# A change to a kernel

A Trainium2 kernel in Tile. Each change is traced through the code before it is run; then its result is given, and at the end why.

## The inputs

From the reference program:

~~~python
D_MODEL = 1024
BATCH = 1
SEQ = 512
DEPTH = 2
GRID_W = 64
ROPE_THETA = 10000.0
Q_BLOCK = 128
CHUNK = 128
LN_EPS = 1e-5
A_HEADS = 4
A_QK_DIM = 32
A_V_DIM = 64
A_WIDTH = A_HEADS * A_V_DIM
B_HEADS = 8
B_KV_HEADS = 2
B_HEAD_DIM = 64
B_GROUP = B_HEADS // B_KV_HEADS
B_WIDTH = B_HEADS * B_HEAD_DIM
C_GROUPS = 4
C_GROUP_DIM = 64
C_WIDTH = C_GROUPS * C_GROUP_DIM
MIX_WIDTH = A_WIDTH + B_WIDTH + C_WIDTH
A_QK_COLS = A_HEADS * 2 * A_QK_DIM
B_KV_COLS = B_KV_HEADS * B_HEAD_DIM
IN_SPLITS = (A_QK_COLS, A_QK_COLS, A_WIDTH, B_WIDTH, B_KV_COLS, B_KV_COLS, C_WIDTH, C_WIDTH)
IN_COLS = sum(IN_SPLITS)
IN_OFFSETS = tuple(int(o) for o in np.cumsum(IN_SPLITS)[:-1])
FFN_HIDDEN = -(-8 * D_MODEL // (3 * 256)) * 256
DEEPNORM_ALPHA = (2 * DEPTH) ** 0.25
DEEPNORM_BETA = (8 * DEPTH) ** -0.25
kernel_name = 'hymba_style_diffattn_gqa_axial_gmlp_deepnorm_encoder'
_drawn_inputs = setup_inputs
def setup_inputs(seed: int = 0) -> dict:
    key = jax.random.key(seed)
    ks = jax.random.split(key, 20)
    nrm = jax.random.normal
    f32 = jnp.float32
    def gain(k, shape):
        return 1.0 + 0.02 * nrm(k, shape, f32)
    def bias(k, shape):
        return 0.02 * nrm(k, shape, f32)
    return {
        'x': nrm(ks[0], (BATCH, SEQ, D_MODEL), f32),
        'w_in': nrm(ks[1], (DEPTH, D_MODEL, IN_COLS), f32) * D_MODEL ** -0.5,
        'w_out': nrm(ks[2], (DEPTH, MIX_WIDTH, D_MODEL), f32) * (MIX_WIDTH ** -0.5 * DEEPNORM_BETA),
        'lam_qk': 0.1 * nrm(ks[3], (DEPTH, 4, A_QK_DIM), f32),
        'a_subln_g': gain(ks[4], (DEPTH, A_V_DIM)),
        'b_q_norm_g': gain(ks[5], (DEPTH, B_HEAD_DIM)),
        'b_k_norm_g': gain(ks[6], (DEPTH, B_HEAD_DIM)),
        'c_ln_g': gain(ks[7], (DEPTH, C_WIDTH)),
        'c_ln_b': bias(ks[8], (DEPTH, C_WIDTH)),
        'c_w_s': nrm(ks[9], (DEPTH, C_GROUPS, CHUNK, CHUNK), f32) * CHUNK ** -0.5,
        'c_b_s': gain(ks[10], (DEPTH, C_GROUPS, CHUNK)),
        'ln1_g': gain(ks[11], (DEPTH, D_MODEL)),
        'ln1_b': bias(ks[12], (DEPTH, D_MODEL)),
        'w_gate': nrm(ks[13], (DEPTH, D_MODEL, FFN_HIDDEN), f32) * D_MODEL ** -0.5,
        'w_up': nrm(ks[14], (DEPTH, D_MODEL, FFN_HIDDEN), f32) * D_MODEL ** -0.5,
        'w_down': nrm(ks[15], (DEPTH, FFN_HIDDEN, D_MODEL), f32) * (FFN_HIDDEN ** -0.5 * DEEPNORM_BETA),
        'ln2_g': gain(ks[16], (DEPTH, D_MODEL)),
        'ln2_b': bias(ks[17], (DEPTH, D_MODEL)),
    }
def setup_inputs(seed=0):
    import zlib
    import numpy as np
    out = dict(_drawn_inputs(seed))
    spreads = {}
    factors = {'lam_qk': 4.083,
     'a_subln_g': 8.0,
     'b_q_norm_g': 8.0,
     'b_k_norm_g': 8.0,
     'c_ln_g': 8.0,
     'c_ln_b': 8.0,
     'c_b_s': 8.0}
    for name, (base, spread) in spreads.items():
        noise = np.random.default_rng([zlib.crc32(name.encode()), seed]).standard_normal(out[name].shape)
        drawn = base * np.exp(spread * noise) if base else spread * noise
        out[name] = __import__('jax').numpy.asarray(drawn.astype(out[name].dtype))
    for name, factor in factors.items():
        out[name] = (out[name] * factor).astype(out[name].dtype)
    return out
~~~

## The kernel

This version passes the check below. Parts that the changes do not touch are left out, as marked.

~~~python
import itertools
import math
import numpy as np
import concourse.bacc as bacc
import concourse.bass as bass
import concourse.tile as tile
from concourse import mybir
from concourse.bass_utils import run_bass_kernel_spmd
from concourse.masks import make_identity
F32 = mybir.dt.float32
F32R = mybir.dt.float32r
AF = mybir.ActivationFunctionType
ALU = mybir.AluOpType
AX = mybir.AxisListType
PSUM = bass.MemoryType.PSUM
P = 128
D = 1024
T = 512
NT = T // P
DEPTH = 2
FFN = 2816
NF = FFN // P
KD = D // P
EPS = 1e-5
ALPHA = (2 * DEPTH) ** 0.25
LAT = {"c out": 1.6, "c": 1.05, "rope_a": 2.23, "split": 3.7, "turned": 0.61, "mix": 1.69, "rope_k": 4.08, "rope_q": 16.38, "split_k": 45.7, "soft_a": 2.05, "soft_b": 2.99, "copy": 1.27, "norm_a": 4.33, "put": 0.72, "ln": 4.93}
RATE = {"rank0": 3.09, "rank1": 2.96, "rank2": 0.16, "rank3": 4.47, "rank4": 4.88, "rank5": 32.35, "rankpv": 2.01, "rankev": 0, "rankx": 0, "a": 2.42, "a1": 2.34, "b": 0.12}
KNOBS = {"pin": 0, "pool1": 2, "pool2": 0, "pool3": 0, "poolac": 0, "poolbb": 1, "da": 2, "db": 3, "t2": 1, "rsb": 1, "ntail": 6, "qm": 1, "sb": 1, "cb": 0, "actdiv": 0, "kdup": 1, "splitq": 0, "splitk": 0, "ropet": 1, "aorder": 0}
def POOLED(key):
    if key[0] == "out":
        return KNOBS["poolbb" if key[2] >= 4 else "poolac"]
    return key[0] == "in" and key[2] > 0 and KNOBS[f"pool{key[2]}"]
def r(ap):
    return ap.bitcast(F32R)
PRI = {"conv1": 147, "conv2": 0, "conv3": 41, "convac": 16, "convbb": 42, "convgu": -17, "convdn": 101, "conv0": 0, "rope_a": -331, "rope_k": -159, "rope_q": 0, "split_a": 0, "turn_a": 44, "kev": -553, "qev": -61, "soft_a": -5, "turn_p": 12, "pv_a": 3, "norm_a": -255, "soft_b": -10, "turn_pb": 0, "pv_b": 5, "ln": -474, "turn_x": 33, "res": -402, "evac_c": 19, "mixc": 17, "tabs": 26}
class pri:
    tc = None
    def __init__(self, name):
        self.n = PRI[name]
    def __enter__(self):
        pri.tc.cur_priority += self.n
    def __exit__(self, *a):
        pri.tc.cur_priority -= self.n
class Flow:
    def __init__(self, nc, tc):
        self.nc, self.tc = nc, tc
        pri.tc = tc
        self.now = 0.0
        self.events = {}
        self.procs = []
    def pin(self, ins):
        if KNOBS["pin"]:
            self.tc.keep_in_program_order(ins)
    def matmul(self, out, lhs, rhs, cost, **kw):
        self.pin(self.nc.tensor.matmul(out, lhs, rhs, **kw))
        self.now += cost
    def transpose(self, out, src, ident):
        self.pin(self.nc.tensor.transpose(out, src, ident))
        self.now += 0.107
    def mark(self, name, delay=0.0):
        self.events[name] = self.now + delay
    def add(self, gen, rank):
        self.procs.append([rank, gen, self.now])
        self.procs.sort(key=lambda p: p[0])
    def start(self, p):
        t = p[2]
        return self.events.get(t, math.inf) if isinstance(t, str) else t
    def run(self):
        while self.procs:
            t = min(self.start(p) for p in self.procs)
            assert t < math.inf, [p[2] for p in self.procs]
            self.now = max(self.now, t)
            p = next(p for p in self.procs if self.start(p) <= self.now)
            try:
                w = next(p[1])
                p[2] = w if isinstance(w, str) else self.now + w
            except StopIteration:
                self.procs.remove(p)
class Trunk:
    def __init__(self, nc, tc, dram, pool, psum):
        self.nc, self.tc, self.d, self.pool = nc, tc, dram, pool
        self.flow = Flow(nc, tc)
        sb = lambda name, n: pool.tile([P, n], F32, name=name)
        self.X = sb("X", NT * D).rearrange("p (t d) -> p t d", t=NT)
        self.XT = sb("XT", 2 * KD * T)
        self.xT = [self.XT[:, i * KD * T:(i + 1) * KD * T].rearrange("p (k t) -> p k t", k=KD) for i in range(2)]
        self.GB = sb("GB", 2 * D)
        self.nring, self.nraw = 8, 2
        RING = sb("RING", self.nring * 1024)
        self.ring = [RING[:, i * 1024:(i + 1) * 1024] for i in range(self.nring)]
        RAW = sb("RAW", self.nraw * 1024)
        self.raw = [RAW[:, i * 1024:(i + 1) * 1024] for i in range(self.nraw)]
        self.rawi = 0
        self.ident = sb("ident", P)
        self.tabs = sb("tabs", 4 * NT * 64)
        self.st = st = sb("st", 480)
        self.banks = [psum.tile([P, T], F32, name=f"bank{i}") for i in range(8)]
        make_identity(nc, self.ident)
        nc.vector.memset(st, -0.5)
        self.mhalf = st[:, 0:8]
        tab = self.tabs.rearrange("p (a t d) -> p a t d", a=4, t=NT)
        self.cosA, self.sinA, self.cosB, self.sinB = (tab[:, i] for i in range(4))
    def region(self, tag, name, n):
        return self.pool.tile([P, n], F32, tag=tag, name=name)
    def start_layer(self, l):
        rope = self.region("r1a", f"rope{l}", 2048).rearrange("p (i t) -> p i t", i=4)
        self.t1, self.t2, self.sq = [rope[:, 0], rope[:, 1]], rope[:, 2], rope[:, 3]
        self.nat = self.region("r1b", f"nat{l}", 2048)
        self.qkA = [self.region(f"qk{i}", f"qkA{i}{l}", 4096).rearrange("p (a m t) -> p a m t", a=2, m=4) for i in range(2)]
        self.early = []
        for tag, n in (("r0", 4), ("kT", 2), ("va", 2)):
            t = self.region(tag, f"early{tag}{l}", n * 1024)
            self.early += [t[:, i * 1024:(i + 1) * 1024] for i in range(n)]
        we = self.region("we", f"we{l}", 6144)
        self.E = we[:, 4096:6144]
# ... lines 116 to 121 left out
    def start_mix_a(self, l):
        self.mixAC = self.region("r0", f"mixAC{l}", 4096).rearrange("p (h k t) -> p h k t", h=2, k=4)
        self.kT = self.region("kT", f"kT{l}", 2048).rearrange("p (a t) -> p a t", a=4)
        va = self.region("va", f"va{l}", 2048)
        self.V = va[:, 0:1536].rearrange("p (t d) -> p t d", t=NT)
        self.oT = va[:, 1536:2048]
    def start_q_b(self, l):
        self.qTB = self.region("qk0", f"qTB{l}", 4096).rearrange("p (h t) -> p h t", h=8)
    def start_mix_b(self, l):
        self.mixB = [self.region(t, f"mixB{t}{l}", 2048).rearrange("p (k t) -> p k t", k=4) for t in ("r1a", "r1b")]
    def start_ffn(self, l):
        slots = []
        for tag, n in (("r0", 4096), ("r1a", 2048), ("r1b", 2048), ("qk0", 4096), ("qk1", 4096), ("kT", 2048), ("we", 6144)):
            t = self.region(tag, f"ffn{tag}{l}", n)
            slots += [t[:, i * 1024:(i + 1) * 1024] for i in range(n // 1024)]
        self.hT, self.extra = slots[:NF], slots[NF:]
        self.SG = self.region("va", f"sg{l}", 2048)
    def mix(self, kk):
        if kk < 4:
            return [self.mixAC[:, i, kk] for i in range(2)]
        return [self.mixB[i][:, kk - 4] for i in range(2)]
    def mm(self, out, lhs, rhs, start, stop):
        lh, ll = r(lhs[0]), r(lhs[1])
        rh, rl = r(rhs[0]), r(rhs[1])
        cost = 0.216 * rhs[0].shape[-1] / T
        self.flow.matmul(out, lh, rh, cost, start=start, stop=False)
        self.flow.matmul(out, lh, rl, cost, start=False, stop=False)
        self.flow.matmul(out, ll, rh, cost, start=False, stop=stop)
    def put(self, dst, src, low=None):
        nc = self.nc
        nc.scalar.copy(out=r(dst[0]), in_=src)
        (low or nc.vector).tensor_tensor(out=r(dst[1]), in0=src, in1=dst[0], op=ALU.subtract)
    def load(self, src, slots, raw=None, on_pool=False):
        nc = self.nc
        hi, lo = slots
        if raw is None:
            raw = self.raw[self.rawi % self.nraw]
            self.rawi += 1
        nc.sync.dma_start(out=raw, in_=src)
        if on_pool == 2:
            nc.scalar.copy(out=r(hi), in_=raw)
            for e, half in ((nc.vector, slice(0, 512)), (nc.gpsimd, slice(512, 1024))):
                e.tensor_tensor(out=r(lo[:, half]), in0=raw[:, half], in1=hi[:, half], op=ALU.subtract)
        else:
            self.put([hi, lo], raw, nc.gpsimd if on_pool else nc.vector)
        return [hi, lo]
def build(nc, tc, d, ctx_pools):
    pool, psum = ctx_pools
    k = Trunk(nc, tc, d, pool, psum)
    NS = 2
    X, xT, B, st, ident = k.X, k.xT, k.banks, k.st, k.ident
    ACT, DVE, POOL, SYNC = nc.scalar, nc.vector, nc.gpsimd, nc.sync
    F = PE = k.flow
    KEEP = 64
    stp = [KEEP]
    def small(n):
        if stp[0] + n > st.shape[1]:
            stp[0] = KEEP
        a = st[:, stp[0]:stp[0] + n]
        stp[0] += n
        return a
    def rsqrt(out, src, n):
        POOL.tensor_tensor(out=out, in0=src, in1=k.mhalf[:, 0:n], op=ALU.pow)
    order = []
    for l in range(DEPTH):
        for p in (1, 0, 2, 3):
            for i in range(4):
                order.append(("in", l, p, i))
        for i in range(8):
            order.append(("out", l, i))
        for j in range(NF):
            order.append(("gu", l, j, 0))
            order.append(("gu", l, j, 1))
        for j in range(NF):
            order.append(("dn", l, j))
    src = {}
    for key in order:
        if key[0] == "in":
            src[key] = d["w_in"][key[1], key[2], key[3]]
        elif key[0] == "out":
            src[key] = d["w_out"][key[1], key[2]]
        elif key[0] == "gu":
            src[key] = d["w_gu"][key[1], key[2], key[3]]
        else:
            src[key] = d["w_dn"][key[1], key[2]]
    free = list(k.ring)
    held = {}
    nxt = [0]
    spare, xfree, efree = [], [], []
    def prefetch():
        while nxt[0] < len(order):
            key = order[nxt[0]]
            pool_ = spare if key[0] == "dn" and len(spare) >= NS else free
            if key[0] == "out" and key[2] < 4:
                pool_ = xfree
            elif key[0] == "in" and key[2] == 0:
                pool_ = efree
            if len(pool_) < NS:
                break
            nxt[0] += 1
            s = [pool_.pop(0) for _ in range(NS)]
            with pri("conv" + (str(key[2]) if key[0] == "in" else ("ac" if key[2] < 4 else "bb") if key[0] == "out" else key[0])):
                held[key] = (k.load(src[key], s, on_pool=POOLED(key)), s, pool_)
    def need(key):
        if key not in held:
            prefetch()
        return held[key][0]
    def done(key):
        _, s, pool_ = held.pop(key)
        if pool_ is spare or pool_ is free:
            pool_.extend(s)
        prefetch()
    def residual(tb, cols, bank, scale, stats):
        xs = X[:, tb, cols]
        if scale is None:
            DVE.tensor_tensor(out=xs, in0=xs, in1=bank, op=ALU.add)
        else:
            DVE.scalar_tensor_tensor(out=xs, in0=xs, scalar=scale, in1=bank, op0=ALU.mult, op1=ALU.add)
        if stats is not None:
            DVE.bn_stats(out=stats, in_=xs)
    def layer_norm(tb, stats, parts=(slice(0, D),)):
        mv = small(2)
        DVE.bn_aggr(out=mv, in_=stats)
        ve = small(1)
        DVE.tensor_scalar_add(out=ve, in0=mv[:, 1:2], scalar1=EPS)
        rs = small(1)
        rsqrt(rs, ve, 1)
        for cols in parts:
            xs, g, b = X[:, tb, cols], k.GB[:, cols], k.GB[:, D + cols.start:D + cols.stop]
            DVE.scalar_tensor_tensor(out=xs, in0=xs, scalar=mv[:, 0:1], in1=g, op0=ALU.subtract, op1=ALU.mult)
            DVE.scalar_tensor_tensor(out=xs, in0=xs, scalar=rs, in1=b, op0=ALU.mult, op1=ALU.add)
            if len(parts) > 1:
                SYNC.dma_start(out=d["out"][tb * P:(tb + 1) * P, cols], in_=xs)
    halves = [slice(0, T), slice(T, D)]
    def load_gb(l, which):
        SYNC.dma_start(out=k.GB[:, 0:D], in_=d[f"ln{which}_g"][l:l + 1, :].broadcast_to([P, D]))
        SYNC.dma_start(out=k.GB[:, D:2 * D], in_=d[f"ln{which}_b"][l:l + 1, :].broadcast_to([P, D]))
# ... lines 259 to 263 left out
    for c in range(KD):
        raw = k.Wall[:, c * T:(c + 1) * T]
        SYNC.dma_start(out=raw, in_=d["xT"][c])
        k.put([x[:, c] for x in xT], raw)
        key = ("in", 0, 1, c // 2)
        half = slice(c % 2 * T, (c % 2 + 1) * T)
        if c % 2 == 0:
            s = [free.pop(0) for _ in range(NS)]
            held[key] = (s, s, free)
            nxt[0] += 1
        raw = raws[c // 2][:, half]
        SYNC.dma_start(out=raw, in_=src[key][:, half])
        k.put([a[:, half] for a in s], raw)
    SYNC.dma_start(out=k.tabs, in_=d["tabs"])
    prefetch()
    def transposes(out, src):
        for c in range(4):
            PE.transpose(out[:, c * P:(c + 1) * P], src(c), ident)
    def split(hi, lo, src, on_pool):
        ACT.copy(out=r(hi), in_=src)
        (POOL if on_pool else DVE).tensor_tensor(out=r(lo), in0=src, in1=hi, op=ALU.subtract)
    tb_ = ((3, 4, 5, 6), (3, 4), (3, 4, 7))[KNOBS['t2']]
    turn_banks, score_banks, prob_banks = (itertools.cycle(B[i] for i in b) for b in (tb_, ((5, 6, 7), (5, 6, 7, 2))[0], (3, 4)))
    def layer(l):
        lam_init = 0.8 - 0.6 * math.exp(-0.3 * l)
        ev = lambda *a: " ".join(str(x) for x in (l,) + a)
        G = k.GB
# ... lines 291 to 298 left out
        SYNC.dma_start(out=wsT, in_=d["c_w_sT"][l])
        SYNC.dma_start(out=clg, in_=d["c_ln_g"][l:l + 1, :].broadcast_to([P, 256]))
        SYNC.dma_start(out=clb, in_=d["c_ln_b"][l:l + 1, :].broadcast_to([P, 256]))
        SYNC.dma_start(out=gq, in_=d["b_q_norm_g"][l:l + 1, :].broadcast_to([P, 64]))
        SYNC.dma_start(out=gk, in_=d["b_k_norm_g"][l:l + 1, :].broadcast_to([P, 64]))
        SYNC.dma_start(out=gsub, in_=d["a_subln_g"][l])
        SYNC.dma_start(out=lamq, in_=d["lam_qk"][l:l + 1, :].broadcast_to([P, 128]))
        SYNC.dma_start(out=bs_, in_=d["c_b_sT"][l])
        E, W = k.E, k.W
        lam = {}
        def lambda_sums():
            pr = small(64)
            lq4 = lamq.rearrange("p (a b c) -> p a b c", a=2, b=2)
            pv = pr.rearrange("p (a c) -> p a c", a=2)
            DVE.tensor_tensor(out=pv, in0=lq4[:, :, 0], in1=lq4[:, :, 1], op=ALU.mult)
            lam["sm"] = st[:, 8:10]
            DVE.tensor_reduce(out=lam["sm"], in_=pv, op=ALU.add, axis=AX.X)
        def lambda_exp():
            le = small(2)
            ACT.activation(out=le, in_=lam["sm"], func=AF.Exp)
            lam["nl"] = st[:, 10:11]
            DVE.scalar_tensor_tensor(out=lam["nl"], in0=le[:, 1:2], scalar=-lam_init, in1=le[:, 0:1], op0=ALU.add, op1=ALU.subtract)
            DVE.tensor_scalar_mul(out=gsub, in0=gsub, scalar1=1.0 - lam_init)
        def in_proj(p, banks, outer_tb, evac, need_x):
            keys = [("in", l, p, i) for i in range(4)]
            def w(kk):
                return [a[:, (kk % 2) * T:(kk % 2 + 1) * T] for a in need(keys[kk // 2])]
            def x_(kk, tb):
                return [a[:, kk, tb * P:(tb + 1) * P] for a in xT]
            if outer_tb:
# ... lines 329 to 340 left out
            else:
# ... lines 342 to 347 left out
                def evacs():
                    for tb in range(NT):
                        if tb > 1:
                            yield ev("split a", tb - 2)
                        evac(tb, B[banks[tb]])
                F.add(evacs(), RATE['rankev'])
                yield 0.0
        def evac_c(tb, bk):
            with pri("evac_c"):
                uv = k.uv[:, tb]
# ... lines 358 to 375 left out
        def take(tb):
            assert tb % 2 not in busy
            busy.add(tb % 2)
        def evac_a(tb, bk):
            with pri("rope_a"):
                t1, t2 = k.t1[tb % 2], k.t2
# ... lines 382 to 392 left out
        def turn_a():
            v4 = lambda t: t.rearrange("p (a m c) -> p a m c", a=2, m=8)
            for tb in range(NT):
# ... lines 396 to 405 left out
                for a in range(2):
                    for i in range(2):
                        with pri("turn_a"):
                            tbk = next(turn_banks)
                            transposes(tbk, lambda c: k.nat[:, (8 * a + 4 * i + c) * P:(8 * a + 4 * i + c + 1) * P])
                            ACT.copy(out=r(k.qkA[i][:, a, :, tb * P:(tb + 1) * P]), in_=tbk.rearrange("p (c t) -> p c t", c=4))
                        yield 0.0
            F.mark(ev("qk a"), LAT["turned"])
        def mix_c():
            yield ev("p0 done")
            k.start_mix_a(l)
            yield ev("c")
            for g2 in range(2):
                with pri("mixc"):
                    mb = B[2]
                    for gg in range(2):
                        g = g2 * 2 + gg
                        mv = mb[:, gg * 256:(gg + 1) * 256].rearrange("p (n d) -> p n d", n=NT)
                        PE.matmul(mv, wsT[:, g], k.vn[:, :, g * 64:(g + 1) * 64], 0.43, start=True, stop=True)
                        DVE.scalar_tensor_tensor(out=k.co[:, :, g * 64:(g + 1) * 64], in0=mv, scalar=bs_[:, g:g + 1],
                                                 in1=k.uv[:, :, g * 64:(g + 1) * 64], op0=ALU.add, op1=ALU.mult)
                yield LAT["mix"]
                with pri("mixc"):
                    tbk = next(turn_banks)
                    transposes(tbk, lambda c: k.co[:, c, g2 * P:(g2 + 1) * P])
                    k.put(k.mix(2 + g2), tbk)
            with pri("tabs"):
                gain_tabs(gk, 1.0, tk[0], tk[1])
                gain_tabs(gq, 64 ** -0.5, tq[0], tq[1])
            F.mark(ev("c mixed"))
        def rope_b(tb, src, nh, t1, t2, sq, cosg, sing, rs, fold):
            n = nh * 64
            t1, t2, sq = t1[:, 0:n], t2[:, 0:n], sq[:, 0:n]
# ... lines 439 to 454 left out
        def gain_tabs(g, scale, dst_c, dst_s):
            gv = g.rearrange("p (a e c) -> p a e c", a=2, e=2)
            rg = rt[:, 0]
            rv = rg.rearrange("p (a e c) -> p a e c", a=2, e=2)
            for e in range(2):
                POOL.tensor_scalar_mul(out=rv[:, :, e], in0=gv[:, :, 1 - e], scalar1=scale)
            gs = rt[:, 1]
            POOL.tensor_scalar_mul(out=gs, in0=g, scalar1=scale)
            POOL.tensor_tensor(out=dst_c, in0=k.cosB, in1=gs.unsqueeze(1).broadcast_to([P, NT, 64]), op=ALU.mult)
            POOL.tensor_tensor(out=dst_s, in0=k.sinB, in1=rg.unsqueeze(1).broadcast_to([P, NT, 64]), op=ALU.mult)
        def evac_k(tb, bk):
            with pri("rope_k"):
                ACT.copy(out=k.V[:, tb], in_=bk[:, 0:384])
                rope_b(tb, bk[:, 384:512], 2, k.t1[tb % 2], k.t2, k.sq, tk[0][:, tb], tk[1][:, tb], small(2), True)
                take(tb)
            F.mark(ev("rope k", tb), LAT["rope_k"])
        def evac_q(tb, bk):
            with pri("rope_q"):
                rope_b(tb, bk, 8, k.t1[tb % 2], k.t2, k.sq, tq[0][:, tb], tq[1][:, tb], rsq[:, tb], False)
                take(tb)
            F.mark(ev("rope q", tb), LAT["rope_q"])
# ... lines 476 to 513 left out
        def attn_a():
# ... lines 515 to 519 left out
            for hp in range(2):
# ... lines 521 to 523 left out
                for qb in range(NT):
                    for hh in range(2):
                        e = [E[:, (2 * (i % 2) + m) * T:(2 * (i % 2) + m + 1) * T] for m in range(2)]
                        i += 1
                        with pri("soft_a"):
                            ss = [s0v[:, qb, hh:hh + 1], small(1)]
                            for m in range(2):
                                S = next(score_banks)
                                PE.matmul(S, r(qk[:, 0, 2 * hh + m, qb * P:(qb + 1) * P]), r(qk[:, 1, 2 * hh + m]), 0.216, start=True, stop=True)
                                nm = small(1)
                                DVE.tensor_reduce(out=nm, in_=S, op=ALU.max, axis=AX.X, negate=True)
                                ACT.activation(out=e[m], in_=S, func=AF.Exp, bias=nm, accum_out=ss[m])
                            r1 = small(1)
                            DVE.reciprocal(out=r1, in_=ss[1])
# ... lines 538 to 550 left out
                lam[hp] = s0s
        def turn_p(job):
            hp, hh, qb, e, t = job
            if hp == hh == qb == 0:
# ... lines 555 to 604 left out
        def attn_b():
# ... lines 606 to 621 left out
            for qb in range(NT):
                yield ev("q", qb)
                for j in range(2):
                    for c in range(4):
                        t_s = F.now
                        with pri("soft_b"):
                            S = next(score_banks)
# ... lines 629 to 647 left out
            for job in pend:
                yield from finish(job)
        def pv_b(qb):
            yield LAT["turned"]
            with pri("pv_b"):
                pv = B[2]
                for kb in range(NT):
                    for j in (1, 0):
                        PE.matmul(pv[64 * j:64 * j + 64, :], k.V[:, kb, 256 + j * 64:256 + (j + 1) * 64], W[j][:, kb], 0.44,
                                  start=kb == 0, stop=kb == NT - 1)
                k.put([m[:, :, qb * P:(qb + 1) * P] for m in k.mixB], pv.rearrange("p (c q) -> p c q", c=4))
            F.mark(ev("pv b", qb))
            F.mark(ev("mix b", qb), LAT["put"])
        def w_out(tb, ks, scale, last, stats):
            for n in range(2):
                for kk in ks:
                    w = need(("out", l, kk))
                    k.mm(B[n], [m[:, tb * P:(tb + 1) * P] for m in k.mix(kk)], [a[:, n * T:(n + 1) * T] for a in w],
                         kk == ks[0], kk == ks[-1])
                    yield 0.0
                with pri("res"):
                    residual(tb, halves[n], B[n], scale, None if stats is None else stats[:, n])
            if last:
                for kk in ks:
                    done(("out", l, kk))
        AC, BB = (0, 1, 2, 3), (4, 5, 6, 7)
        def turn_x(tb, banks, name):
            yield LAT["ln"]
            for hf in range(2):
                with pri("turn_x"):
                    transposes(banks[hf], lambda c: X[:, tb, (hf * 4 + c) * P:(hf * 4 + c + 1) * P])
                    k.put([x[:, hf * 4:hf * 4 + 4, tb * P:(tb + 1) * P] for x in xT], banks[hf].rearrange("p (c t) -> p c t", c=4))
                if hf == 0:
                    yield 0.0
            F.mark(name, LAT["put"])
        pairs = [(0, 1), (5, 6), (2, 7), (3, 4)]
        def gate_up(j, bk, toks):
            for a in range(2):
                w = need(("gu", l, j, a))
                for kk in range(KD):
                    k.mm(B[bk[a]][:, toks], [q[:, kk * P:(kk + 1) * P] for q in w], [x[:, kk, toks] for x in xT],
                         kk == 0, kk == KD - 1)
                    yield 0.0
        def hidden(j, bk):
            done(("gu", l, j, 0))
            done(("gu", l, j, 1))
            sg = k.SG[:, (j % 2) * T:(j % 2 + 1) * T]
            ACT.activation(out=sg, in_=B[bk[0]], func=AF.Silu)
            DVE.tensor_tensor(out=sg, in0=sg, in1=B[bk[1]], op=ALU.mult)
            k.put([k.hT[j][:, 0:T], k.hT[j][:, T:2 * T]], sg)
        def down(j, tb, cols, bank, first=0, last=NF - 1):
            w = need(("dn", l, j))
            hp = [k.hT[j][:, i * T + tb * P:i * T + (tb + 1) * P] for i in range(NS)]
            k.mm(bank, hp, [a[:, cols] for a in w], j == first, j == last)
        def ffn():
            k.start_ffn(l)
            spare.extend(k.extra)
            early, late = slice(0, 2 * P), slice(2 * P, T)
            yield ev("y", 0)
            yield ev("y", 1)
            for j in range(2):
                yield from gate_up(j, pairs[j % 4], early)
            yield ev("y", 2)
            yield ev("y", 3)
            for j in range(2):
                yield from gate_up(j, pairs[j % 4], late)
                hidden(j, pairs[j % 4])
            for j in range(2, NF):
                yield from gate_up(j, pairs[j % 4], slice(0, T))
                hidden(j, pairs[j % 4])
            dbank = [pairs[(NF - 4 + i) % 4] for i in range(4)]
            mid = NF - KNOBS['ntail']
            for j in range(mid):
                for tb in range(NT):
                    for n in range(2):
                        cut = l == DEPTH - 1 and tb == NT - 1 and n == 1
                        down(j, tb, halves[n], B[dbank[tb][n]], 0, mid - 1 if cut else NF - 1)
                spare.append(k.hT[j])
                done(("dn", l, j))
                yield 0.0
            for tb in range(NT):
                parts = list(halves)
                end = l == DEPTH - 1 and tb == NT - 1
                if end:
                    residual(tb, halves[1], B[dbank[tb][1]], ALPHA, None)
                    parts[1:] = [slice(T, T + 256), slice(T + 256, D)]
                stats = small(18)[:, 0:6 * len(parts)].rearrange("p (a c) -> p a c", c=6)
                for i, cols in enumerate(parts):
                    cut = end and i > 0
                    bank = B[dbank[0][i - 1]][:, 0:256] if cut else B[dbank[tb][i]]
                    for j in range(mid, NF):
                        down(j, tb, cols, bank, mid if cut else 0)
                        yield 0.0
                    with pri("ln"):
                        residual(tb, cols, bank, None if cut else ALPHA, stats[:, i])
                if tb == NT - 1:
                    for j in range(mid, NF):
                        done(("dn", l, j))
                    spare.clear()
                with pri("ln"):
                    layer_norm(tb, stats, *([parts] if end else []))
                if l == DEPTH - 1:
                    if not end:
                        SYNC.dma_start(out=d["out"][tb * P:(tb + 1) * P, :], in_=X[:, tb])
                else:
                    F.add(turn_x(tb, [B[dbank[tb][0]], B[dbank[tb][1]]], f"{l + 1} x {tb}"), 0)
        def main():
# ... lines 755 to 764 left out
            yield ev("mix a")
            for tb in range(NT):
                yield from w_out(tb, AC, ALPHA, tb == NT - 1, None)
            for tb in range(NT):
                yield ev("mix b", tb)
                stats = small(12).rearrange("p (a c) -> p a c", a=2)
                yield from w_out(tb, BB, None, tb == NT - 1, stats)
                with pri("ln"):
                    layer_norm(tb, stats)
                if tb == NT - 1:
                    load_gb(l, 2)
                F.add(turn_x(tb, [B[3], B[4]], ev("y", tb)), RATE['rankx'])
            yield from ffn()
        return main, [turn_a, turn_b, attn_a, out_a, attn_b, mix_c]
    def trunk():
        for l in range(DEPTH):
            if l > 0:
                k.start_layer(l)
                efree.extend(k.early)
                prefetch()
            main, others = layer(l)
            for i, g in enumerate(others):
                F.add(g(), RATE[f'rank{i}'])
            yield from main()
# ... lines 789 to 791 left out
    def cs(pos, dim):
        inv = (1.0 / (np.float32(10000.0) ** (np.arange(0, dim, 2, dtype=np.float32) / np.float32(dim)))).astype(np.float32)
        ang = pos.astype(np.float32)[:, None] * inv[None, :]
        ang = np.concatenate([ang, ang], axis=-1)
        sgn = np.concatenate([-np.ones(dim // 2, np.float32), np.ones(dim // 2, np.float32)])
        return np.cos(ang).astype(np.float32), (np.sin(ang) * sgn).astype(np.float32)
# ... lines 798 to 802 left out
    tabs = [np.concatenate([ca * s, ca], 1), np.concatenate([sa * s, sa], 1),
            np.concatenate([cr, cc], 1), np.concatenate([sr, sc], 1)]
    a = np.stack(tabs).reshape(4, NT, P, 64)
    return np.ascontiguousarray(a.transpose(2, 0, 1, 3).reshape(P, 4 * NT * 64).astype(np.float32))
def lay_out(i):
    c = np.ascontiguousarray
    x = np.asarray(i["x"])[0]
    L = DEPTH
# ... lines 811 to 818 left out
    gu = np.stack([np.asarray(i["w_gate"]), np.asarray(i["w_up"])], 1)
    w_gu = gu.reshape(L, 2, KD, P, NF, P).transpose(0, 4, 1, 3, 2, 5).reshape(L, NF, 2, P, 1024)
# ... lines 821 to 829 left out
def kernel(**inputs):
    arrays = lay_out(inputs)
    nc = bacc.Bacc("TRN2", target_bir_lowering=False, num_devices=1)
    d = {n: nc.dram_tensor(n, a.shape, mybir.dt.from_np(a.dtype), kind="ExternalInput").ap() for n, a in arrays.items()}
    d["out"] = nc.dram_tensor("out", (T, D), F32, kind="ExternalOutput").ap()
    with tile.TileContext(nc) as tc:
        with tc.tile_pool(name="sb", bufs=1) as pool, tc.tile_pool(name="ps", bufs=1, space=PSUM) as psum:
            build(nc, tc, d, (pool, psum))
    res = run_bass_kernel_spmd(nc, [arrays], core_ids=[0])
    return res.results[0]["out"].reshape(1, T, D)
~~~

## The check

Each version is built for the chip and then run in the instruction-level simulator with its race detector on. The run must end, and the outputs must be finite and agree with the reference within bounds. A version can fail by a data race, a semaphore race, a deadlock, NaN or inf, wrong values, a read of memory that it has not written, or a refusal by the build. The simulator fills memory that was never written with NaN and refuses most reads of bytes that still belong to an earlier tile. Tile gives a tile its slot at its first write; tiles of one tag take their slots in the order in which the code first writes them, while other ready work may be reordered; a deadlock over slots is found when the kernel is built.

## Change 1, to the kernel above

~~~diff
--- before.py
+++ after.py
@@ -26,13 +26,19 @@
 LAT = {"c out": 1.6, "c": 1.05, "rope_a": 2.23, "split": 3.7, "turned": 0.61, "mix": 1.69, "rope_k": 4.08, "rope_q": 16.38, "split_k": 45.7, "soft_a": 2.05, "soft_b": 2.99, "copy": 1.27, "norm_a": 4.33, "put": 0.72, "ln": 4.93}
 RATE = {"rank0": 3.09, "rank1": 2.96, "rank2": 0.16, "rank3": 4.47, "rank4": 4.88, "rank5": 32.35, "rankpv": 2.01, "rankev": 0, "rankx": 0, "a": 2.42, "a1": 2.34, "b": 0.12}
 KNOBS = {"pin": 0, "pool1": 2, "pool2": 0, "pool3": 0, "poolac": 0, "poolbb": 1, "da": 2, "db": 3, "t2": 1, "rsb": 1, "ntail": 6, "qm": 1, "sb": 1, "cb": 0, "actdiv": 0, "kdup": 1, "splitq": 0, "splitk": 0, "ropet": 1, "aorder": 0}
+NEARLY = 4
+SUMS_ON_DVE = ()
+PRODUCTS = [(j, i) for n in range(0, NEARLY, 2) for i in (1, 2) for j in (n, n + 1)]
+PRODUCTS += [(j, i) for n in range(0, NF, 2) for i in (1, 7, 6, 2, 5, 4, 3) for j in (n, n + 1)
+             if n >= NEARLY or i not in (1, 2)]
 def POOLED(key):
     if key[0] == "out":
         return KNOBS["poolbb" if key[2] >= 4 else "poolac"]
     return key[0] == "in" and key[2] > 0 and KNOBS[f"pool{key[2]}"]
 def r(ap):
     return ap.bitcast(F32R)
-PRI = {"conv1": 147, "conv2": 0, "conv3": 41, "convac": 16, "convbb": 42, "convgu": -17, "convdn": 101, "conv0": 0, "rope_a": -331, "rope_k": -159, "rope_q": 0, "split_a": 0, "turn_a": 44, "kev": -553, "qev": -61, "soft_a": -5, "turn_p": 12, "pv_a": 3, "norm_a": -255, "soft_b": -10, "turn_pb": 0, "pv_b": 5, "ln": -474, "turn_x": 33, "res": -402, "evac_c": 19, "mixc": 17, "tabs": 26}
+PRI = {"conv1": 147, "conv2": 0, "conv3": 41, "convac": 16, "convbb": 42, "convgu": -17, "convdn": 101, "conv0": 0, "rope_a": -331, "rope_k": -159, "rope_q": 0, "split_a": 0, "turn_a": 44, "kev": -553, "qev": -61, "soft_a": -5, "turn_p": 12, "pv_a": 3, "norm_a": -255, "soft_b": -10, "turn_pb": 0, "pv_b": 5, "ln": -474, "turn_x": 33, "wsum": 0, "convhd": 0, "strassen": 0, "res": -402, "evac_c": 19, "mixc": 17, "tabs": 26}
+MID = NF - KNOBS["ntail"]
 class pri:
     tc = None
     def __init__(self, name):
@@ -106,7 +112,10 @@
         rope = self.region("r1a", f"rope{l}", 2048).rearrange("p (i t) -> p i t", i=4)
         self.t1, self.t2, self.sq = [rope[:, 0], rope[:, 1]], rope[:, 2], rope[:, 3]
         self.nat = self.region("r1b", f"nat{l}", 2048)
-        self.qkA = [self.region(f"qk{i}", f"qkA{i}{l}", 4096).rearrange("p (a m t) -> p a m t", a=2, m=4) for i in range(2)]
+        qk0 = self.region("qk0", f"qkA0{l}", 4096)
+        four = lambda t: t.rearrange("p (m t) -> p m t", m=4)
+        self.qkA = [[four(qk0[:, 0:2048]), four(qk0[:, 2048:4096])],
+                    [four(self.region(f"qk1{a}", f"qkA1{a}{l}", 2048)) for a in "qk"]]
         self.early = []
         for tag, n in (("r0", 4), ("kT", 2), ("va", 2)):
             t = self.region(tag, f"early{tag}{l}", n * 1024)
@@ -129,24 +138,42 @@
         self.qTB = self.region("qk0", f"qTB{l}", 4096).rearrange("p (h t) -> p h t", h=8)
     def start_mix_b(self, l):
         self.mixB = [self.region(t, f"mixB{t}{l}", 2048).rearrange("p (k t) -> p k t", k=4) for t in ("r1a", "r1b")]
+    def start_blocks(self, l):
+        r0, q = self.region("r0", f"blkr{l}", 4096), self.region("qk1q", f"blkq{l}", 2048)
+        two = lambda t: [t[:, i * 1024:(i + 1) * 1024].rearrange("p (k t) -> p k t", k=4) for i in range(2)]
+        at = [self.XT[:, i * 2048:(i + 1) * 2048] for i in range(4)] + [r0[:, 0:2048], r0[:, 2048:4096], q]
+        self.blk = dict(zip((1, 2, 4, 5, 6, 7, 3), (two(t) for t in at)))
+        raw = self.region("qk1k", f"blkraw{l}", 2048)
+        self.rawA = two(raw)
+    def start_sums(self, l):
+        t = self.region("we", f"xsum{l}", 5120)
+        self.xsum = [[t[:, (5 * i + j) * T:(5 * i + j + 1) * T] for j in range(5)] for i in range(2)]
     def start_ffn(self, l):
-        slots = []
-        for tag, n in (("r0", 4096), ("r1a", 2048), ("r1b", 2048), ("qk0", 4096), ("qk1", 4096), ("kT", 2048), ("we", 6144)):
-            t = self.region(tag, f"ffn{tag}{l}", n)
-            slots += [t[:, i * 1024:(i + 1) * 1024] for i in range(n // 1024)]
-        self.hT, self.extra = slots[:NF], slots[NF:]
-        self.SG = self.region("va", f"sg{l}", 2048)
+        hid = []
+        for tag, n in (("kT", 4), ("va", 4), ("r1a", 4), ("r1b", 4), ("qk0", 8)):
+            t = self.region(tag, f"ffn{tag}{l}", n * T)
+            hid += [t[:, i * T:(i + 1) * T] for i in range(n)]
+        self.hid, temps = hid[:NF], hid[NF:]
+        self.m7 = [t[:, 0:T // 2] for t in temps]
+        self.up2 = [t[:, T // 2:T] for t in temps]
+    def start_weights(self, l):
+        we = self.region("we", f"ffnwe{l}", 6144)
+        self.raw2 = [we[:, i * 1024:(i + 1) * 1024] for i in range(2)]
+        self.wsum = [[we[:, 2048 + (4 * i + j) * T:2048 + (4 * i + j + 1) * T] for j in range(4)] for i in range(2)]
+    def slots(self, tag, name, n):
+        t = self.region(tag, name, n * 1024)
+        return [t[:, i * 1024:(i + 1) * 1024] for i in range(n)]
     def mix(self, kk):
         if kk < 4:
             return [self.mixAC[:, i, kk] for i in range(2)]
         return [self.mixB[i][:, kk - 4] for i in range(2)]
-    def mm(self, out, lhs, rhs, start, stop):
+    def mm(self, out, lhs, rhs, start, stop, **kw):
         lh, ll = r(lhs[0]), r(lhs[1])
         rh, rl = r(rhs[0]), r(rhs[1])
         cost = 0.216 * rhs[0].shape[-1] / T
-        self.flow.matmul(out, lh, rh, cost, start=start, stop=False)
-        self.flow.matmul(out, lh, rl, cost, start=False, stop=False)
-        self.flow.matmul(out, ll, rh, cost, start=False, stop=stop)
+        self.flow.matmul(out, lh, rh, cost, start=start, stop=False, **kw)
+        self.flow.matmul(out, lh, rl, cost, start=False, stop=False, **kw)
+        self.flow.matmul(out, ll, rh, cost, start=False, stop=stop, **kw)
     def put(self, dst, src, low=None):
         nc = self.nc
         nc.scalar.copy(out=r(dst[0]), in_=src)
@@ -189,47 +216,97 @@
                 order.append(("in", l, p, i))
         for i in range(8):
             order.append(("out", l, i))
+        order += [("gu", l, j, i) for j, i in PRODUCTS]
         for j in range(NF):
-            order.append(("gu", l, j, 0))
-            order.append(("gu", l, j, 1))
-        for j in range(NF):
-            order.append(("dn", l, j))
+            order += [("hd", l, j), ("dn", l, j)]
     src = {}
     for key in order:
         if key[0] == "in":
             src[key] = d["w_in"][key[1], key[2], key[3]]
         elif key[0] == "out":
             src[key] = d["w_out"][key[1], key[2]]
-        elif key[0] == "gu":
-            src[key] = d["w_gu"][key[1], key[2], key[3]]
-        else:
+        elif key[0] == "dn":
             src[key] = d["w_dn"][key[1], key[2]]
     free = list(k.ring)
     held = {}
     nxt = [0]
-    spare, xfree, efree = [], [], []
+    xfree, efree, hfree, more = [], [], [], []
+    hidden_done = set()
+    raw_at, sums = {}, {}
+    def raw_gu(l, j, a, early):
+        key = (l, j, a, early)
+        if key not in raw_at:
+            raw_at[key] = (k.raw2 if a else k.raw)[j % 2]
+            SYNC.dma_start(out=raw_at[key], in_=d["w_gu"][l, j, a])
+        return raw_at[key]
+    def operand_gu(l, j, i):
+        early = j < NEARLY and i in (1, 2)
+        half = lambda a, h: raw_gu(l, j, a, early)[:, h * T:(h + 1) * T]
+        if i == 1:
+            return half(0, 0)
+        if i == 2:
+            return half(0, 1)
+        if i == 3:
+            return half(1, 1)
+        key = (l, j, i)
+        if key not in sums:
+            n = (7, 5, 6, 4).index(i)
+            if i == 7:
+                x, y = half(1, 1), half(1, 0)
+            elif i == 5:
+                x, y = half(1, 0), half(0, 0)
+            elif i == 6:
+                x, y = half(1, 1), operand_gu(l, j, 5)
+            else:
+                x, y = half(0, 1), operand_gu(l, j, 6)
+            sums[key] = k.wsum[j % 2][n]
+            with pri("wsum"):
+                (DVE if i in SUMS_ON_DVE else POOL).tensor_tensor(out=sums[key], in0=x, in1=y, op=ALU.subtract)
+        return sums[key]
     def prefetch():
         while nxt[0] < len(order):
             key = order[nxt[0]]
-            pool_ = spare if key[0] == "dn" and len(spare) >= NS else free
+            pool_, n = free, NS
             if key[0] == "out" and key[2] < 4:
                 pool_ = xfree
             elif key[0] == "in" and key[2] == 0:
                 pool_ = efree
-            if len(pool_) < NS:
+            elif key[0] == "gu":
+                n = 1
+                if not (key[2] < NEARLY and key[3] in (1, 2)) and ready["weights"] != key[1]:
+                    break
+            elif key[0] == "hd":
+                n = 1
+                if (key[1], key[2]) not in hidden_done:
+                    break
+                if key[2] >= MID:
+                    pool_ = hfree
+            pools = [more, free] if key[0] in ("gu", "hd", "dn") and pool_ is free else [pool_]
+            if sum(len(x) for x in pools) < n:
                 break
             nxt[0] += 1
-            s = [pool_.pop(0) for _ in range(NS)]
+            s = []
+            for x in pools:
+                s += [(x.pop(0), x) for _ in range(min(n - len(s), len(x)))]
+            homes = [x for _, x in s]
+            s = [b for b, _ in s]
             with pri("conv" + (str(key[2]) if key[0] == "in" else ("ac" if key[2] < 4 else "bb") if key[0] == "out" else key[0])):
-                held[key] = (k.load(src[key], s, on_pool=POOLED(key)), s, pool_)
+                if n == 1:
+                    parts = [s[0][:, 0:T], s[0][:, T:2 * T]]
+                    k.put(parts, operand_gu(*key[1:]) if key[0] == "gu" else k.hid[key[2]])
+                    held[key] = (parts, s, homes)
+                else:
+                    held[key] = (k.load(src[key], s, on_pool=POOLED(key)), s, homes)
+    ready = {"weights": -1}
     def need(key):
         if key not in held:
             prefetch()
         return held[key][0]
     def done(key):
-        _, s, pool_ = held.pop(key)
-        if pool_ is spare or pool_ is free:
-            pool_.extend(s)
+        _, s, homes = held.pop(key)
+        for b, x in zip(s, homes):
+            if x is free or x is more:
+                x.append(b)
         prefetch()
     def residual(tb, cols, bank, scale, stats):
         xs = X[:, tb, cols]
@@ -269,7 +346,7 @@
         half = slice(c % 2 * T, (c % 2 + 1) * T)
         if c % 2 == 0:
             s = [free.pop(0) for _ in range(NS)]
-            held[key] = (s, s, free)
+            held[key] = (s, s, [free] * NS)
             nxt[0] += 1
         raw = raws[c // 2][:, half]
         SYNC.dma_start(out=raw, in_=src[key][:, half])
@@ -408,7 +485,7 @@
                         with pri("turn_a"):
                             tbk = next(turn_banks)
                             transposes(tbk, lambda c: k.nat[:, (8 * a + 4 * i + c) * P:(8 * a + 4 * i + c + 1) * P])
-                            ACT.copy(out=r(k.qkA[i][:, a, :, tb * P:(tb + 1) * P]), in_=tbk.rearrange("p (c t) -> p c t", c=4))
+                            ACT.copy(out=r(k.qkA[i][a][:, :, tb * P:(tb + 1) * P]), in_=tbk.rearrange("p (c t) -> p c t", c=4))
                         yield 0.0
             F.mark(ev("qk a"), LAT["turned"])
         def mix_c():
@@ -529,7 +606,7 @@
                             ss = [s0v[:, qb, hh:hh + 1], small(1)]
                             for m in range(2):
                                 S = next(score_banks)
-                                PE.matmul(S, r(qk[:, 0, 2 * hh + m, qb * P:(qb + 1) * P]), r(qk[:, 1, 2 * hh + m]), 0.216, start=True, stop=True)
+                                PE.matmul(S, r(qk[0][:, 2 * hh + m, qb * P:(qb + 1) * P]), r(qk[1][:, 2 * hh + m]), 0.216, start=True, stop=True)
                                 nm = small(1)
                                 DVE.tensor_reduce(out=nm, in_=S, op=ALU.max, axis=AX.X, negate=True)
                                 ACT.activation(out=e[m], in_=S, func=AF.Exp, bias=nm, accum_out=ss[m])
@@ -680,49 +757,112 @@
                 if hf == 0:
                     yield 0.0
             F.mark(name, LAT["put"])
-        pairs = [(0, 1), (5, 6), (2, 7), (3, 4)]
-        def gate_up(j, bk, toks):
-            for a in range(2):
-                w = need(("gu", l, j, a))
-                for kk in range(KD):
-                    k.mm(B[bk[a]][:, toks], [q[:, kk * P:(kk + 1) * P] for q in w], [x[:, kk, toks] for x in xT],
-                         kk == 0, kk == KD - 1)
+        def turn_xs(tb, banks, name):
+            yield LAT["ln"]
+            if tb == 2:
+                yield ev("pv b", NT - 1)
+                k.start_sums(l)
+            cols = slice((tb % 2) * P, (tb % 2 + 1) * P)
+            part = lambda i: [a[:, :, cols] for a in k.blk[i]]
+            flat = lambda t: t.rearrange("p (c t) -> p c t", c=4)
+            src = [flat(banks[hf]) for hf in range(2)]
+            for hf in range(2):
+                with pri("turn_x"):
+                    transposes(banks[hf], lambda c: X[:, tb, (hf * 4 + c) * P:(hf * 4 + c + 1) * P])
+                    if tb < 2:
+                        ACT.copy(out=k.rawA[hf][:, :, cols], in_=src[hf])
+                        k.put(part(1 + hf), src[hf])
+                if hf == 0:
                     yield 0.0
-        def hidden(j, bk):
-            done(("gu", l, j, 0))
-            done(("gu", l, j, 1))
-            sg = k.SG[:, (j % 2) * T:(j % 2 + 1) * T]
-            ACT.activation(out=sg, in_=B[bk[0]], func=AF.Silu)
-            DVE.tensor_tensor(out=sg, in0=sg, in1=B[bk[1]], op=ALU.mult)
-            k.put([k.hT[j][:, 0:T], k.hT[j][:, T:2 * T]], sg)
+            if tb >= 2:
+                with pri("turn_x"):
+                    r22, s1, s2, s3, s4 = (flat(t) for t in k.xsum[tb - 2])
+                    a11, a12 = (k.rawA[i][:, :, cols] for i in range(2))
+                    DVE.tensor_tensor(out=s3, in0=a11, in1=src[0], op=ALU.subtract)
+                    ACT.copy(out=r22, in_=src[1])
+                    k.put(part(7), s3)
+                    DVE.tensor_tensor(out=s1, in0=src[0], in1=r22, op=ALU.add)
+                    DVE.tensor_tensor(out=s2, in0=s1, in1=a11, op=ALU.subtract)
+                    k.put(part(6), s2)
+                    k.put(part(5), s1)
+                    k.put(part(4), src[1])
+                    DVE.tensor_tensor(out=s4, in0=a12, in1=s2, op=ALU.subtract)
+                    k.put(part(3), s4)
+            F.mark(name, LAT["put"])
+        HT = slice(0, T // 2), slice(T // 2, T)
+        def product(j, i, bank, start):
+            w = need(("gu", l, j, i))
+            for kk in range(4):
+                k.mm(bank[:, HT[0]], [q[:, kk * P:(kk + 1) * P] for q in w], [x[:, kk] for x in k.blk[i]],
+                     start and kk == 0, kk == 3, skip_group_check=True)
+                if kk < 3:
+                    yield 0.0
+            done(("gu", l, j, i))
+        def gates(j, i, bank, bk):
+            h1, h2 = (k.hid[j][:, c] for c in HT)
+            p, q, v = (B[b][:, HT[0]] for b in bk)
+            m7, up2 = k.m7[j % 2], k.up2[j % 2]
+            with pri("strassen"):
+                if i == 1:
+                    if j < NEARLY:
+                        ACT.copy(out=h2, in_=p)
+                    else:
+                        ACT.copy(out=q, in_=p)
+                elif i == 2:
+                    ACT.activation(out=h1, in_=p, func=AF.Silu)
+                elif i == 7:
+                    ACT.copy(out=m7, in_=v)
+                    if j < NEARLY:
+                        DVE.tensor_copy(out=q, in_=h2)
+                elif i == 6:
+                    ACT.copy(out=v, in_=q)
+                elif i == 5:
+                    DVE.tensor_tensor(out=up2, in0=v, in1=m7, op=ALU.add)
+                elif i == 4:
+                    DVE.tensor_tensor(out=h2, in0=q, in1=m7, op=ALU.add)
+                    ACT.activation(out=h2, in_=h2, func=AF.Silu)
+                    POOL.tensor_tensor(out=h2, in0=h2, in1=up2, op=ALU.mult)
+                elif i == 3:
+                    DVE.tensor_tensor(out=h1, in0=h1, in1=v, op=ALU.mult)
+                    hidden_done.add((l, j))
+        def gate_up():
+            k.start_ffn(l)
+            got = 0
+            for j, i in PRODUCTS:
+                while got < 4 and not (j < NEARLY and i in (1, 2) and got >= 2):
+                    yield ev("y", got)
+                    got += 1
+                    if got == 4:
+                        k.start_weights(l)
+                        ready["weights"] = l
+                        more.extend(k.slots("qk1k", f"slotk{l}", 2))
+                        prefetch()
+                if j < NEARLY and i in (1, 2):
+                    p = (5, 6, 2, 7)[j]
+                else:
+                    p = ((5, 6), (2, 7))[j // 2 % 2][j % 2]
+                bk = (p, (0, 1)[j % 2], (3, 4)[j % 2])
+                bank = B[bk[{1: 0, 2: 0, 6: 1, 4: 1, 7: 2, 5: 2, 3: 2}[i]]]
+                yield from product(j, i, bank, i in (1, 7))
+                gates(j, i, bank, bk)
+                yield 0.0
+            more.extend(k.slots("qk1q", f"slotq{l}", 2))
+            hfree.extend(k.slots("we", f"slotw{l}", 6))
+            prefetch()
         def down(j, tb, cols, bank, first=0, last=NF - 1):
             w = need(("dn", l, j))
-            hp = [k.hT[j][:, i * T + tb * P:i * T + (tb + 1) * P] for i in range(NS)]
+            hp = [a[:, tb * P:(tb + 1) * P] for a in need(("hd", l, j))]
             k.mm(bank, hp, [a[:, cols] for a in w], j == first, j == last)
         def ffn():
-            k.start_ffn(l)
-            spare.extend(k.extra)
-            early, late = slice(0, 2 * P), slice(2 * P, T)
-            yield ev("y", 0)
-            yield ev("y", 1)
-            for j in range(2):
-                yield from gate_up(j, pairs[j % 4], early)
-            yield ev("y", 2)
-            yield ev("y", 3)
-            for j in range(2):
-                yield from gate_up(j, pairs[j % 4], late)
-                hidden(j, pairs[j % 4])
-            for j in range(2, NF):
-                yield from gate_up(j, pairs[j % 4], slice(0, T))
-                hidden(j, pairs[j % 4])
-            dbank = [pairs[(NF - 4 + i) % 4] for i in range(4)]
-            mid = NF - KNOBS['ntail']
+            yield from gate_up()
+            dbank = [(2, 7), (5, 6), (0, 1), (3, 4)]
+            mid = MID
             for j in range(mid):
                 for tb in range(NT):
                     for n in range(2):
                         cut = l == DEPTH - 1 and tb == NT - 1 and n == 1
                         down(j, tb, halves[n], B[dbank[tb][n]], 0, mid - 1 if cut else NF - 1)
-                spare.append(k.hT[j])
+                done(("hd", l, j))
                 done(("dn", l, j))
                 yield 0.0
             for tb in range(NT):
@@ -743,7 +883,9 @@
                 if tb == NT - 1:
                     for j in range(mid, NF):
                         done(("dn", l, j))
-                    spare.clear()
+                        held.pop(("hd", l, j))
+                    more.clear()
+                    hfree.clear()
                 with pri("ln"):
                     layer_norm(tb, stats, *([parts] if end else []))
                 if l == DEPTH - 1:
@@ -765,6 +907,7 @@
             yield ev("mix a")
             for tb in range(NT):
                 yield from w_out(tb, AC, ALPHA, tb == NT - 1, None)
+            k.start_blocks(l)
             for tb in range(NT):
                 yield ev("mix b", tb)
                 stats = small(12).rearrange("p (a c) -> p a c", a=2)
@@ -773,7 +916,7 @@
                     layer_norm(tb, stats)
                 if tb == NT - 1:
                     load_gb(l, 2)
-                F.add(turn_x(tb, [B[3], B[4]], ev("y", tb)), RATE['rankx'])
+                F.add(turn_xs(tb, [B[3], B[4]], ev("y", tb)), RATE['rankx'])
             yield from ffn()
         return main, [turn_a, turn_b, attn_a, out_a, attn_b, mix_c]
     def trunk():
~~~

### Trace

1. The diff, hunk by hunk.
- `NEARLY`, `PRODUCTS`, `MID` = 16, and three new `PRI` keys.
- `qkA[1]` moves from tag `qk1` (4096) to `qk1q` and `qk1k` (2048 each); the indexing in `turn_a` and `attn_a` follows.
- New regions: `blk` (XT, `r0`, `qk1q`), `rawA` (`qk1k`), `xsum`, `raw2`, `wsum` (`we`), and `hid`, `m7`, `up2` (`kT`, `va`, `r1a`, `r1b`, `qk0`).
- `mm` forwards `**kw`.
- `order`, `prefetch`, `done`: one-slot keys `gu` and `hd`, pools `more` and `hfree`.
- `turn_xs` replaces `turn_x` after LN1, on banks 3 and 4.
- `product`, `gates`, `gate_up`: seven products, p in 5/6/2/7, q in 0/1, v in 3/4.
- `down` reads `hd`; `dbank` is fixed; `start_blocks` is called in `main`.

Left out: most of `main`, `start_layer`, `attn_a`, `attn_b`, including the lines that fill `xfree`.

2. Algebra. A11 and A12 are tokens 0–255 with features 0–511 and 512–1023; A21 and A22 are `src[0]` and `src[1]` for tb 2, 3. `cols` uses `tb % 2`, pairing token t with t+256. The code forms s3 = A11−A21, s1 = A21+A22, s2 = s1−A11, s4 = A12−s2. `w_gu` is [P, KD, 128], so `half(a, h)` is K-chunks 4h..4h+3. Gate gives B11, B21; up gives B12, B22. Operand 5 = B12−B11, 6 = B22−op5, 7 = B22−B12, 4 = B21−op6, the negated Winograd T4, so its product is added.

3. One late block, j=4, order 1, 7, 6, 2, 5, 4, 3, banks p=5, q=0, v=3.
- 1: p=M1, copied to q.
- 7: v=M7, copied to `m7`.
- 6: q=M1+M6, copied to v.
- 2: p=M1+M2=C11, `h1`=silu.
- 5: v=M1+M6+M5; `up2`=v+M7=C22.
- 4: q+M7=C21; `h2`=silu·`up2`.
- 3: v+M3=C12; `h1`*=v.

Partner j=5 uses banks 6, 1, 4 and `m7[1]`, `up2[1]`: disjoint. For j<4, M1 is parked in `h2` and restored by `DVE.tensor_copy(out=q, in_=h2)` at i=7, before i=4 overwrites `h2`. Last pair: 20//2%2=0, p=5, 6.

4. Does product 6 add onto the seed in q or overwrite it? It runs with `start` false. The Trainium skill, PSUM — Partial Sum Buffer, states that ScalarE and VectorE writes leave the written-bits alone, and warns that such a matmul overwrites where an earlier first matmul left them clear. The last matmuls into B[0], B[1] are `k.mm(B[n], ..., kk == ks[0], ...)` in `w_out`, writing all 512 columns on 128 partitions: bits set. Within `gate_up` `start` is `i in (1, 7)`, which lands on p and v only, so banks 0 and 1 are never cleared and the seed is added to. In v, product 7 clears the bank and sets columns 0:256, the columns that products 5 and 3 use. Product 2 follows product 1 in the same p columns.

5. Operand legality. `s3` and `s1` take one PSUM input each, which is the purpose of `r22`; `up2`, `h2`, `h1` and `put(part(4), src[1])` likewise. PSUM writes by ACT and DVE are fp32. POOL touches `wsum`, `raw`, `raw2`, `h2`, `up2`, all SBUF. Shapes: `part`, `a11`, `flat` are [128,4,128]; lhsT [128,128], rhs [128,256], output 256 columns. All `r()` operands come from `put`. In-place and same-engine chains (`s1`→`s2`→`s4`, `h2`) are tile accesses that Tile orders.

6. Does B[3] survive the `yield 0.0` for tb≥2, where it is read only after hf=1? tb 2 first waits on `ev("pv b", NT - 1)`, so the attention users of banks 3 and 4 have been issued. tb 0 and 1 were added earlier at the same rank and finish first. tb 3 sorts after tb 2, so tb 2 resumes first and `start_sums` has run before `k.xsum[1]` is used. Early products use 5, 6, 2, 7; v banks begin after `y 3`.

7. Tag succession in program order.
- `r0`: mixAC is read by `w_out(AC)`, then `blkr`, first written at tb 2.
- `qk1q`: qkA, `blkq`, then `slotq` after product (21,3).
- `qk1k`: qkA, `blkraw` (columns 0:128 at tb 0, 128:256 at tb 1, read at tb 2, 3), `slotk` after `y 3`.
- `we`: `xsum` after `pv b 3`, `ffnwe` after `y 3`, `slotw` after the loop.
- `start_ffn` runs after `w_out(3, BB)`, the last reader of mixB; 4+4+4+4+8 = 24 slices = 22 `hid` + 2 temps.

Each old tile's printed readers precede the new tile's first write, so no slot cycle forms. `qk1` 4096 becomes 2×2048 and `we` stays at 6144: SBUF total unchanged.

8. Staging buffers. Early order is (0,1),(1,1),(0,2),(1,2),(2,1): `raw[0]` is reloaded for j=2 after the put of (0,2). The key carries `early`, so late use for j<4 reloads the gate weights. Among the early products, and again among the late ones, all products of a pair precede the next pair, so `raw`, `raw2`, `wsum[j % 2]` are consumed before reuse. `dn` loads touch `k.raw` only after every `gu` key in `order`. `ready["weights"] != key[1]` holds back `raw2` and `wsum` until `start_weights`.

9. Slot counts. Four `out` BB keys hold 8 ring slots; their `done` frees them for the 8 early keys. Later 8+2 slots cycle one per product. `hd` j is put only once `(l, j)` is in `hidden_done`, with both halves written. For j<16 a step needs 3 slots and returns 3. The tail holds `dn` 16–21 together: 12 slots, against 8 + 2 + 2 = 12, an exact fit; `hd` 16–21 takes the 6 of `hfree`. `need` finds its key each time. At tb 3 all 8 ring slots return to `free` for the next layer's `in` p=1, and `more`, `hfree` are cleared.

10. Down projection and XT. `j == first` starts each of the eight banks, so leftovers from `gate_up` are overwritten. The cut reuses banks 2 and 7 after tb 0's residual. XT blocks 1, 2, 4, 5 are last read by the products; `turn_x` then rewrites all of xT for layer 1. Removed with the old `hidden` and `gate_up` are the waits on `y 0..3`, which reappear in the `got` loop: blocks 1, 2 need `y 0`, `y 1`; the rest need `y 2`, `y 3`.

11. Weighing. No fault follows from the printed lines. The riskiest new access is product 6 accumulating onto an engine-written seed in banks 0 and 1, closed by the full-width `k.mm(B[n], ...)` in `w_out` and by `i in (1, 7)`. Residual risks are the extra rounding of the operand sums against the bound, the builder's treatment of `skip_group_check`, and the lines left out. The forecast is a pass.

Verdict before the run: it passes the check (chance of passing: 80 in 100).

### Result

The version passed the check.

## Why change 1 passed

A near version deadlocked:

~~~text
DeadlockException: Deadlock detected!
Tile qkA1k1_5188 (needed by I-5310, InstTensorCopy from kernel.py::482) is waiting for a slot of tag 'qk1k' of pool 'sb' (bufs=1); all of that tag's slots are held by slotk0_2085.
If the tiles on a line above must be live at the same time, raise bufs= for their tag or give some of them another tag.
  line 972, in kernel: with tile.TileContext(nc) as tc:
~~~

From that version to this one (the hunks that bear on the fault; 2 others are left out):

~~~diff
--- before.py
+++ after.py
@@ -282,15 +282,20 @@
                 if key[2] >= MID:
                     pool_ = hfree
-            if len(pool_) < n:
+            pools = [more, free] if key[0] in ("gu", "hd", "dn") and pool_ is free else [pool_]
+            if sum(len(x) for x in pools) < n:
                 break
             nxt[0] += 1
-            s = [pool_.pop(0) for _ in range(n)]
+            s = []
+            for x in pools:
+                s += [(x.pop(0), x) for _ in range(min(n - len(s), len(x)))]
+            homes = [x for _, x in s]
+            s = [b for b, _ in s]
             with pri("conv" + (str(key[2]) if key[0] == "in" else ("ac" if key[2] < 4 else "bb") if key[0] == "out" else key[0])):
                 if n == 1:
                     parts = [s[0][:, 0:T], s[0][:, T:2 * T]]
                     k.put(parts, operand_gu(*key[1:]) if key[0] == "gu" else k.hid[key[2]])
-                    held[key] = (parts, s, pool_)
+                    held[key] = (parts, s, homes)
                 else:
-                    held[key] = (k.load(src[key], s, on_pool=POOLED(key)), s, pool_)
+                    held[key] = (k.load(src[key], s, on_pool=POOLED(key)), s, homes)
     ready = {"weights": -1}
     def need(key):
@@ -299,7 +304,8 @@
         return held[key][0]
     def done(key):
-        _, s, pool_ = held.pop(key)
-        if pool_ is free:
-            pool_.extend(s)
+        _, s, homes = held.pop(key)
+        for b, x in zip(s, homes):
+            if x is free or x is more:
+                x.append(b)
         prefetch()
     def residual(tb, cols, bank, scale, stats):
@@ -830,5 +836,5 @@
                         k.start_weights(l)
                         ready["weights"] = l
-                        free.extend(k.slots("qk1k", f"slotk{l}", 2))
+                        more.extend(k.slots("qk1k", f"slotk{l}", 2))
                         prefetch()
                 if j < NEARLY and i in (1, 2):
@@ -841,5 +847,5 @@
                 gates(j, i, bank, bk)
                 yield 0.0
-            free.extend(k.slots("qk1q", f"slotq{l}", 2))
+            more.extend(k.slots("qk1q", f"slotq{l}", 2))
             hfree.extend(k.slots("we", f"slotw{l}", 6))
             prefetch()
@@ -879,5 +885,5 @@
                         done(("dn", l, j))
                         held.pop(("hd", l, j))
-                    free[:] = [b for b in free if any(b is x for x in k.ring)]
+                    more.clear()
                     hfree.clear()
                 with pri("ln"):
~~~

The weak place is the handover of the borrowed slots `slotk` and `slotq` to layer 1. The pool has `bufs=1`, so a tag's next tile waits until the last access to the current one. The message shows such a wait: `qkA1k1_5188` waits for tag `qk1k`, held by `slotk0_2085`.

In the near version these slots went into `free`. At the tail, `dn` 16–21 hold 8+2+2 = 12 slots. Each `done(("dn", l, j))` calls `prefetch()`, so layer 1's four `in` keys with p=1 take 8 slots before `free[:] = [b for b in free if ...]` runs, and the filter sees only the other 4. Which slices are among the 8 is not printed, but the message names `slotk0_2085` as still holding the tag in layer 1. Such a slice returns to `free` at its own `done` and keeps receiving layer 1 weights. The filter does not run again before the end of layer 1's `ffn`, so layer 1's `gu` keys draw it too. Products 7, 6 and 3 read blocks built from `rawA`, a tile of tag `qk1k` that comes after `qkA1k1`; the message does not name these readers. Tile found the cycle while building, so no program resulted.

The same `done` loop stands in the passing version. There `pools = [more, free] if key[0] in ("gu", "hd", "dn") and pool_ is free else [pool_]` keeps `in` and `out` keys off `more`, `homes` sends each slot of `free` or `more` back to its own list, and `more.clear()` ends their use within the layer. `slotq` gets the same protection; its failure is not run.

The trace in hindsight. The forecast was right. Step 9 came nearest: 12 tail slots against 8+2+2, ring slots only for the next layer, `more` cleared. It never quoted the `pools` line that does the protecting. Step 7 stopped its `qk1k` chain at `slotk`, short of layer 1's `qkA`, and step 11 named the PSUM seed as the riskiest access and did not list this risk.

Step 5 is false in "All `r()` operands come from `put`": `r(qk[0]...)` and `r(qk[1]...)` are written by `ACT.copy` in `turn_a`.

Step 6 (attention's use of banks 3 and 4) and step 7 (readers of `we`, `kT`, `va`) rested on left-out lines. The pass settles the rounding bound, `skip_group_check` and the seeded accumulation in the simulator; the chip is not run.

To carry over. When slices of a tagged `bufs=1` tile are lent to a free list, check which keys can draw them at every `prefetch` call, including those made inside `done` before the list is cleaned. Follow the tag on to its first tile in the next layer.
